# A change to a kernel

A Trainium2 kernel in raw Bass. Each change is traced through the code before it is run; then its result is given, and at the end why.

## The inputs

From the reference program:

~~~python
D_MODEL = 1024
BATCH = 1
SEQ = 512
DEPTH = 1
DEC_BATCH = 8
DEC_SEQ = 8
PAST_LEN = 256
PAGE_SIZE = 128
D_RNN = D_MODEL
LRU_BLOCKS = 16
LRU_BLOCK = D_RNN // LRU_BLOCKS
LRU_CONV = 4
LRU_C = 8.0
ATT_PATTERNS = ((128, 1), (512, 4), (2048, 16))
N_GROUPS = len(ATT_PATTERNS)
HEADS_PER_GROUP = 4
HEAD_DIM = 128
ATT_W = N_GROUPS * HEADS_PER_GROUP * HEAD_DIM
ATT_OUT = HEADS_PER_GROUP * HEAD_DIM
ATT_Q_BLOCK = 128
D_FF = 3 * D_MODEL
FFN_CONV = 3
N_IN = 2 * D_RNN + 3 * ATT_W + 2 * D_MODEL
IN_SPLITS = (D_RNN, 2 * D_RNN, 2 * D_RNN + ATT_W, 2 * D_RNN + 2 * ATT_W,
             2 * D_RNN + 3 * ATT_W, 2 * D_RNN + 3 * ATT_W + D_MODEL)
NORM_EPS = 1e-6
NEG_BIG = -1e30
kernel_name = 'hawk_dilated_swa_convffn_step'
~~~

The reference program's inputs, by name, type and shape:

~~~text
x_prompt: float32 [1, 512, 1024]
x_sample: float32 [8, 8, 1024]
state_lru_h: float32 [1, 8, 1024]
state_lru_conv: float32 [1, 8, 3, 1024]
cache_k_g0: float32 [1, 8, 128, 4, 128]
cache_v_g0: float32 [1, 8, 128, 4, 128]
cache_k_g1: float32 [1, 8, 256, 4, 128]
cache_v_g1: float32 [1, 8, 256, 4, 128]
cache_k_g2: float32 [1, 8, 256, 4, 128]
cache_v_g2: float32 [1, 8, 256, 4, 128]
state_ffn_conv: float32 [1, 8, 2, 6144]
norm1_g: float32 [1, 1024]
w_in: float32 [1, 1024, 8704]
conv_a_w: float32 [1, 4, 1024]
conv_a_b: float32 [1, 1024]
lru_wa: float32 [1, 16, 64, 64]
lru_ba: float32 [1, 1024]
lru_wx: float32 [1, 16, 64, 64]
lru_bx: float32 [1, 1024]
lru_lambda: float32 [1, 1024]
q_norm_g: float32 [1, 3, 128]
k_norm_g: float32 [1, 3, 128]
w_br_a: float32 [1, 1024, 1024]
w_br_b: float32 [1, 512, 1024]
w_out: float32 [1, 1024, 1024]
norm2_g: float32 [1, 1024]
w_up: float32 [1, 1024, 6144]
conv_f_w: float32 [1, 3, 6144]
conv_f_b: float32 [1, 6144]
w_down: float32 [1, 3072, 1024]
~~~

## The kernel

This version passes the check below. Parts that the changes do not touch are left out, as marked.

~~~python
from contextlib import ExitStack
import concourse.bass as bass
from concourse import mybir
F32 = mybir.dt.float32
F32R = mybir.dt.float32r
ALU = mybir.AluOpType
ACT = mybir.ActivationFunctionType
AX_X = mybir.AxisListType.X
P = 128
D = 1024
KT = D // P
SEQ = 512
NB, NT = 8, 8
NS = NB * NT
TOK = SEQ + NS
HALF = TOK // 2
PAST = 256
NG, NH, HD = 3, 4, 128
AW = NG * NH * HD
# ... lines 20 to 22 left out
XA0, GA0, Q0, K0, V0, GTA0, GTB0 = 0, D, 2 * D, 2 * D + AW, 2 * D + 2 * AW, 2 * D + 3 * AW, 3 * D + 3 * AW
# ... lines 24 to 26 left out
C_ID, C_ONE, C_EPS, C_PM = 0, P, 2 * P, 2 * P + 1
C_SM = C_PM + 9 * P
C_N = C_SM + 4 * P + NG * NS
V_CW, V_CB, V_BA, V_BX, V_LAM, V_N1, V_N2, V_SC, V_H0 = 0, 4, 5, 6, 7, 8, 9, 10, 34
V_N = 42
F_W, F_B, F_S, F_N = 0, 3, 4, 20
# ... lines 33 to 35 left out
LW = XW - XPAD
LS0 = XS0
UPAD, USEQ = 2, 2 + NT
US0 = UPAD + SEQ
UW = US0 + NB * USEQ
CW = UW - UPAD
NRAW, NSPL = 4, 2
U_LRU = 9 * NH
U_MRG = U_LRU + 2 * KT
# ... lines 45 to 49 left out
PPR = NPAIR // NRND
# ... lines 51 to 55 left out
def ffn_steps():
    for i in range(NPAIR):
        yield "up", i, 0
        for r in range(NRND):
            if i == min((r + 1) * PPR, NPAIR - 1):
# ... lines 61 to 69 stand in the diff
    w_br_b = t["w_br_b"][0].rearrange("(k p) n -> p k n", p=P)
    w_out = t["w_out"][0].rearrange("(k p) n -> p k n", p=P)
    w_up = t["w_up"][0].rearrange("(k p) n -> p k n", p=P)
    w_down = t["w_down"][0].rearrange("(k p) n -> p k n", p=P)
# ... lines 74 to 77 left out
    for hp in range(NH):
        for g in range(NG):
            for base in (K0, Q0):
                units.append(cols(w_in, base + (g * NH + hp) * HD))
        for g in range(NG):
            units.append(cols(w_in, V0 + (g * NH + hp) * HD))
    for c in range(KT):
        units += [cols(w_in, XA0 + c * P), cols(w_in, GA0 + c * P)]
    for m in range(KT):
        units += [cols(w_in, GTA0 + m * P), cols(w_in, GTB0 + m * P),
                  cols(w_br_b, m * P, 0, NH), cols(w_br_a, m * P)]
# ... lines 89 to 100 left out
    with ctx:
        def sb(name, shape, dt=F32, at=ctx):
            return at.enter_context(nc.sbuf_tensor(name, shape, dt))
# ... lines 104 to 114 left out
        h_hi = sb("h_hi", [P, KT, TOK], F32R)
        with ExitStack() as m:
            x_t = sb("x_t", [P, KT, TOK], at=m)
        h_lo = sb("h_lo", [P, KT, TOK], F32R)
        ident, ones = const[:, C_ID:C_ID + P], const[:, C_ONE:C_ONE + P]
# ... lines 120 to 133 left out
        att_hi = sb("att_hi", [P, NH, TOK], F32R, mid)
        att_lo = sb("att_lo", [P, NH, TOK], F32R, mid)
        with ExitStack() as m:
# ... lines 137 to 141 left out
            NKC = 6
            kc = sb("kc", [P, NKC, 4, HD], at=m)
            vc = sb("vc", [P, NB, 4, HD], at=m)
            kcT = sb("kcT", [P, 2, 4 * P], at=m)
            o_sb = sb("o_sb", [P, 2, HD], at=m)
            stat = sb("stat", [P, 4, 8], at=m)
            k_tok = sb("k_tok", [P, 5, NG, HD], at=m)
            v_tok = sb("v_tok", [P, 5, NG, HD], at=m)
# ... lines 150 to 200 left out
        ps = [ctx.enter_context(nc.psum_tensor(f"ps{i}", [P, 1024], F32)) for i in range(4)]
        acc = [p[:, :].rearrange("p (h n) -> p h n", h=2)[:, :, 0:HALF] for p in ps]
        NORM, TRN = 2, 3
# ... lines 204 to 209 left out
        acc_free = [sem("acc_free0"), sem("acc_free1")]
# ... lines 211 to 215 left out
        tok_ps, tok_ready = sem("tok_ps"), sem("tok_ready")
        kv_out = [sem(f"kv_out{i}") for i in range(2 * NG)]
        s_zero, q_dia_rdy = sem("s_zero"), sem("q_dia_rdy")
        sc_ps, sc_read, mx_ready, p_ready, pT_ps, pT_ready = (sem(x) for x in ("sc_ps", "sc_read", "mx_ready", "p_ready", "pT_ps", "pT_ready"))
        o_ps, r_ready, o_ready, at_ps, at_hi_rdy, at_ready = (sem(x) for x in ("o_ps", "r_ready", "o_ready", "at_ps", "at_hi_rdy", "at_ready"))
        kc_in = [sem(f"kc_in{i}") for i in range(NKC // 2)]
        vc_in = sem("vc_in")
        kcT_ps, kcT_used = sem("kcT_ps"), sem("kcT_used")
        kcT_rdy = [sem("kcT_rdy0"), sem("kcT_rdy1")]
# ... lines 225 to 230 left out
        root2_rdy, rinv2_rdy, xg2_hi, xg2_lo = (sem(x) for x in ("root2_rdy", "rinv2_rdy", "xg2_hi", "xg2_lo"))
        u_pad, f_link, cg_rdy, gl_rdy, cv_rdy, gm_rdy, g_hi_rdy, g_lo_rdy = (sem(x) for x in ("u_pad", "f_link", "cg_rdy", "gl_rdy", "cv_rdy", "gm_rdy", "g_hi_rdy", "g_lo_rdy"))
        fst_rdy, fst_ps, frow_rdy, f_out = sem("fst_rdy"), sem("fst_ps"), sem("frow_rdy"), sem("f_out")
        yt_ps, yt_rdy, y_out = sem("yt_ps"), sem("yt_rdy"), sem("y_out")
# ... lines 235 to 244 stand in the diff
            return ap.rearrange("p (r i) -> p i r", r=NCLS)
        def in_time(ap):
            return ap.rearrange("p (i r) -> p i r", r=NCLS)
        def seqs(ap, width):
            return ap.rearrange("p (b n) -> p b n", n=width)
        def taken(eng, u):
            eng.wait_ge(acc_free[u % 2], u // 2 + 1)
        block = ctx.enter_context(nc.Block())
        @block.sync
        def _(sp):
# ... lines 255 to 259 left out
            sp.dma_start(x_tok[0:NS, 4, :], t["x_sample"].rearrange("b t d -> (b t) d")).then_inc(xs_in, 16)
            for q in range(4):
                c = slice(q * D // 4, (q + 1) * D // 4)
# ... lines 263 to 271 left out
        def _(pool):
            for rows, name in ((slice(V_CW, V_CB), "conv_a_w"), (slice(V_CB, V_BA), "conv_a_b"),
# ... lines 274 to 276 left out
                src = t[name]
                pool.dma_start(nat_v[rows, :], src[0] if len(src.shape) == 3 else src).then_inc(s_nat, 16)
# ... lines 279 to 284 left out
            for c in range(1, KT, 2):
                pool.wait_ge(hn_hi, c + 1)
                pool.tensor_tensor(h_lo[:, c, :], hn[:, c % NHN, :], h_hi[:, c, :], ALU.subtract).then_inc(hn_lo[1], 1)
# ... lines 288 to 291 left out
            pool.wait_ge(acc_free[1], 1)
# ... lines 293 to 301 left out
            def load_k(hp, b):
                n = hp * NB + b
                if n >= NKC:
                    pool.wait_ge(kcT_ps, n - NKC + 2)
                cached(kc[:, n % NKC:n % NKC + 2, :, :], "k", hp, b, 2, kc_in[n % NKC // 2])
            def load_v(hp):
                if hp:
                    pool.wait_ge(o_ps, 5 * hp - 4)
                cached(vc[:, :, :, :], "v", hp, 0, NB, vc_in)
            for hp in range(NH):
                load_v(hp)
                for b in range(0, NKC, 2):
                    load_k(hp, b)
                for kv, buf in enumerate((k_tok, v_tok)):
                    for g in range(NG):
                        pool.wait_ge(tok_ready, hp * 6 + NG * kv + g + 1)
                        o_p, o_s = out[4 + 2 * g + kv][0, 0], out[13 + 2 * g + kv]
                        s = kv_out[2 * g + kv]
                        if g == 0:
                            dst = o_p[:, hp, :].rearrange("(i r) d -> i r d", r=NCLS)
                            pool.dma_start(dst, buf[P - SEQ // 16:P, 0:4, g, :]).then_inc(s, 16)
                        else:
                            dst = o_p[:, hp, :].rearrange("(i r) d -> i r d", r=NCLS)
                            pool.dma_start(dst, buf[:, 0:4, g, :]).then_inc(s, 16)
# ... lines 326 to 334 stand in the diff
            pool.wait_ge(gw_zero, 3)
            for buf, name in ((wa, "lru_wa"), (wx, "lru_wx")):
                src = t[name][0].rearrange("(c j) d e -> j d c e", j=2)
                for j in range(2):
                    pool.dma_start(buf[64 * j:64 * j + 64, :, 64 * j:64 * j + 64], src[j]).then_inc(gw_in, 16)
            for c in range(KT):
# ... lines 341 to 343 left out
                pool.tensor_tensor(a_2[:, :], a_a[:, :], a_a[:, :], ALU.mult).then_inc(a2_rdy, 1)
            pool.wait_ge(y_lo_rdy, KT)
            pool.dma_start(x_tok2[:, 0:4, :], t["x_prompt"][0].rearrange("(n p) d -> p n d", p=P)).then_inc(x2_in, 16)
            pool.dma_start(x_tok2[0:NS, 4, :], t["x_sample"].rearrange("b t d -> (b t) d")).then_inc(x2_in, 16)
# ... lines 348 to 352 left out
            for r in range(NRND):
                pool.wait_ge(frow_rdy, 4 * (r + 1))
                for half in range(2):
                    for q in range(2):
                        c0 = half * DFF + r * PPR * P + q * 4 * P
                        src = f_row[:, 2 * half + q, :]
                        pool.dma_start(out[10][0, 0, :, c0:c0 + 4 * P], src[0:2, :]).then_inc(f_out, 16)
                        pool.dma_start(out[19][0].rearrange("b s d -> (b s) d")[:, c0:c0 + 4 * P], src[2:18, :]).then_inc(f_out, 16)
            for m in range(KT):
# ... lines 362 to 364 left out
                pool.dma_start(out[1].rearrange("b t d -> (b t) d")[:, m * P:(m + 1) * P],
                               y_tok[0:NS, 4, m * P:(m + 1) * P]).then_inc(y_out, 16)
            for s in kv_out:
                pool.wait_ge(s, 32 * NH)
# ... lines 369 to 372 left out
        def _(pe):
            mm, tr = pe.matmul, pe.transpose
            def unit(u, x_hi, x_lo, ready=None, between={}):
                pe.wait_ge(lo_ready, u + 1)
                if u >= 2:
                    pe.wait_ge(acc_free[u % 2], u // 2)
                a, n = ps[u % 2], nkt[u]
                for k in range(n):
                    if k in between:
                        between[k]()
                    if ready:
                        ready(k)
                    for w, x in ((w_hi, x_hi), (w_hi, x_lo), (w_lo, x_hi)):
                        for h in range(2):
                            last = mm(a[:, 512 * h:512 * h + HALF], w[:, u % NSPL, k, :],
                                      x[:, k, HALF * h:HALF * (h + 1)],
                                      start=(k == 0 and x is x_hi and w is w_hi), stop=(k == n - 1 and w is w_lo))
                last.then_inc(unit_done, 1)
            def feature_sum(src, k, n):
                for h in range(2):
                    last = mm(ps[NORM][:, 512 * h:512 * h + HALF], ones, src[:, HALF * h:HALF * (h + 1)],
# ... lines 394 to 399 left out
            for c in range(KT):
                last = tr(ps[NORM][:, c * NS:(c + 1) * NS], x_tok[0:NS, 4, c * P:(c + 1) * P], ident[0:NS, 0:NS])
            last.then_inc(xs_ps, 1)
            def x_to_features(c):
# ... lines 404 to 406 left out
                for n in range(4):
                    last = tr(ps[TRN][:, 512 * (c % 2) + n * P:512 * (c % 2) + (n + 1) * P], x_tok[:, n, c * P:(c + 1) * P], ident)
                last.then_inc(x_ps, 1)
# ... lines 410 to 417 left out
            def vector_rows():
                pe.wait_ge(s_nat, 16 * 9)
                pe.wait_ge(x_copied, KT)
                for c in range(KT):
                    last = tr(ps[TRN][:, c * V_N:(c + 1) * V_N], nat_v[:, c * P:(c + 1) * P], ident[0:V_N, 0:V_N])
                last.then_inc(vt_ps, 1)
            def ffn_vector_rows():
                pe.wait_ge(s_nat_f, 48)
                pe.wait_ge(vt_ready, 1)
                for h in range(2):
                    for c in range(FT):
                        last = tr(ps[TRN][:, 512 * h + c * F_N:512 * h + (c + 1) * F_N],
                                  nat_f[:, (h * FT + c) * P:(h * FT + c + 1) * P], ident[0:F_N, 0:F_N])
                last.then_inc(vt_ps, 1)
            x_to_features(0)
            x_to_features(1)
            def qk_norm_sum(hp, j):
# ... lines 435 to 438 left out
                if hp and j == 0:
                    pe.wait_ge(sc_read, 5 * hp)
                feature_sum(qk_sq, 0, 1).then_inc(qk_sum, 1)
            def to_rows(hp, g, kv):
                n = hp * 6 + NG * kv + g
                if kv:
                    taken(pe, hp * 9 + 6 + g)
                else:
                    pe.wait_ge(qk_ready, hp * 6 + 2 * g + 1)
                if n:
                    pe.wait_ge(tok_ready, n)
                if hp and g == 0 and not kv:
                    pe.wait_ge(at_ready, 5 * hp)
# ... lines 452 to 460 stand in the diff
                    for p in range(2):
# ... lines 462 to 468 stand in the diff
            def cached_keys_T(hp, b):
                n = hp * NB + b
# ... lines 471 to 484 stand in the diff
                    if b == 0:
                        pe.wait_ge(q_dia_rdy, hp + 1)
                        continue
                    n = hp * NB + b - 1
                    pe.wait_ge(kcT_rdy[n % 2], n // 2 + 1)
                    for g, c0, cn in ((0, 0, P), (1, P, 2 * P), (2, 3 * P, P)):
                        last = mm(ps[2][0:NS, c0:c0 + cn], q_dia[:, g, (b - 1) * NS:b * NS], kcT[:, n % 2, c0:c0 + cn],
                                  start=(b == 1 and g == 0), stop=(b == NB), skip_group_check=True)
                    last.then_inc(kcT_used, 1)
                for g in range(NG):
                    last = mm(ps[2][0:NS, 512 + g * NS:512 + (g + 1) * NS], qT[:, g, SEQ:TOK], kT[:, g, SEQ:TOK],
                              start=True, stop=True)
                last.then_inc(sc_ps, 1)
            def probs_T(hp, i):
                e = hp * 5 + i
# ... lines 500 to 505 stand in the diff
                        last = tr(ps[TRN][:, n * P:(n + 1) * P], pr[:, n * P:(n + 1) * P], ident)
                else:
                    for n in range(4):
                        tr(ps[TRN][:, n * NS:(n + 1) * NS], pr[0:NS, n * P:(n + 1) * P], ident[0:NS, 0:NS])
                    for g in range(NG):
                        last = tr(ps[TRN][0:NS, 512 + g * NS:512 + (g + 1) * NS],
                                  pr[0:NS, 512 + g * NS:512 + (g + 1) * NS], ident[0:NS, 0:NS])
                last.then_inc(pT_ps, 1)
            def values(hp, i):
                e, r = hp * 5 + i, i - 1
                pe.wait_ge(pT_ready, e + 1)
                if e:
                    pe.wait_ge(o_ready, e)
                if i:
# ... lines 520 to 530 stand in the diff
                pe.wait_ge(o_ready, e + 1)
# ... lines 532 to 546 stand in the diff
                        if j in K_ROWS[lag]:
                            to_rows(hp, K_ROWS[lag].index(j), 0)
# ... lines 549 to 559 stand in the diff
                        start_step(KT)
                    elif j == 1:
                        unit(j, xg_hi, xg_lo)
                    elif j == 2:
                        unit(j, h_hi, h_lo, lambda k: (pe.wait_ge(hn_hi, k + 1), pe.wait_ge(hn_lo[k % 2], k // 2 + 1)),
                             {1: vector_rows, 3: norm_sum})
                    elif j == 3:
# ... lines 567 to 582 stand in the diff
                for i, w in enumerate((wa, wx)):
                    for h in range(2):
                        last = mm(ps[2 + i][:, 512 * h:512 * h + LW // 2], w[:, c, :],
# ... lines 586 to 593 stand in the diff
                unit(U_MRG + 4 * m + 1, h_hi, h_lo)
                unit(U_MRG + 4 * m + 2, att_hi, att_lo)
                if m == 0:
                    pe.wait_ge(y_hi_rdy, KT)
                    pe.wait_ge(y_lo_rdy, KT)
                unit(U_MRG + 4 * m + 3, y_hi, y_lo)
                if m == 0:
                    pe.wait_ge(gate_read, KT)
                    pe.wait_ge(lst_rdy, KT)
                    for c in range(KT):
                        last = tr(ps[2][0:36, c * P:(c + 1) * P], l_st[:, c, :], ident)
                    last.then_inc(lst_ps, 1)
            pe.wait_ge(lrow_rdy, 1)
            def x2_products(c):
                if c < KT:
# ... lines 609 to 612 left out
                    for n in range(4):
                        tr(ps[3][:, n * P:(n + 1) * P], x_tok2[:, n, c * P:(c + 1) * P], ident)
                    tr(ps[3][:, SEQ:TOK], x_tok2[0:NS, 4, c * P:(c + 1) * P], ident[0:NS, 0:NS]).then_inc(x2_ps, 1)
# ... lines 616 to 622 left out
            def state_rows(r):
                pe.wait_ge(fst_rdy, (r + 1) * PPR)
                for q in range(4):
                    if r and q == 0:
                        pe.wait_ge(frow_rdy, 4 * r)
                    for i in range(4):
                        last = tr(ps[2 + q // 2][0:18, 512 * (q % 2) + i * P:512 * (q % 2) + (i + 1) * P],
                                  f_st[:, 4 * q + i, :], ident)
                last.then_inc(fst_ps, 1)
            def y_rows(m):
# ... lines 633 to 639 left out
                tr(ps[3][0:NS, SEQ:SEQ + P], x2[:, m, SEQ:TOK], ident).then_inc(yt_ps, 1)
# ... lines 641 to 655 left out
        def _(act):
# ... lines 657 to 679 left out
            A(root[:, :].rearrange("p (h n) -> p h n", h=2), acc[NORM], ACT.Sqrt, scale=1.0 / D, bias=eps).then_inc(root_ready, 1)
            def first_qk(j):
                act.wait_ge(acc_free[j], 1)
# ... lines 683 to 688 left out
            for c in range(KT):
                act.wait_ge(hn_ready, c + 1)
                A(h_hi[:, c, :], hn[:, c % NHN, :], ACT.Copy).then_inc(hn_hi, 1)
# ... lines 692 to 701 left out
            def head_unit(hp, j):
# ... lines 703 to 706 left out
                if j < 6:
# ... lines 708 to 713 left out
                    g = (j % 2) * NG + j // 2
                    gain = gains[:, KT + g:KT + g + 1]
                    A(qk_gn[:, n % 2, :].rearrange("p (h n) -> p h n", h=2), a, ACT.Identity, scale=gain).then_inc(acc_free[u % 2], 1)
                else:
                    n = hp * 6 + j - NG
                    if j > 6:
                        act.wait_ge(tok_ps, n)
                    i0 = HALF // NCLS
                    vi = by_class(vT[:, 0:SEQ])
                    A(vi[:, 0:i0, :], in_time(ps[u % 2][:, 0:HALF]), ACT.Copy)
                    A(vi[:, i0:P, :], in_time(ps[u % 2][:, 512:512 + SEQ - HALF]), ACT.Copy)
                    A(vT[:, SEQ:TOK], ps[u % 2][:, 512 + SEQ - HALF:512 + HALF], ACT.Copy).then_inc(acc_free[u % 2], 1)
            def qk_root_of(hp, j):
# ... lines 727 to 729 left out
                    act.wait_ge(qk_rinv, n)
                A(qk_rt[:, :].rearrange("p (h n) -> p h n", h=2), acc[NORM], ACT.Sqrt, scale=1.0 / HD, bias=eps).then_inc(qk_root, 1)
            def rows_of(hp, g, kv):
                n = hp * 6 + NG * kv + g
# ... lines 734 to 742 stand in the diff
                rows, n = (P, 6 * P) if i else (NS, 4 * P + NG * NS)
                pr = prob[0:rows, e % 2, 0:n]
                A(pr, pr, ACT.Exp, bias=stat[0:rows, e % 4, 2:3], accum_out=stat[0:rows, e % 4, 3:4]).then_inc(p_ready, 1)
            def take_probs_T(hp, i):
                e = hp * 5 + i
                act.wait_ge(pT_ps, e + 1)
                if e:
                    act.wait_ge(o_ps, e)
                if i:
                    A(probT[:, :], ps[TRN][:, 0:6 * P], ACT.Copy).then_inc(pT_ready, 1)
                else:
                    act.wait_ge(s_zero, 2)
                    for n in range(4):
                        src = ps[TRN][:, n * NS:(n + 1) * NS]
                        A(diag(p_dia[:, n, :]), src.rearrange("p (b t) -> p b t", b=NB), ACT.Copy)
                    A(p_new[:, :], ps[TRN][0:NS, 512:512 + NG * NS], ACT.Copy).then_inc(pT_ready, 1)
# ... lines 759 to 777 stand in the diff
                    if j in K_ROWS[lag]:
                        rows_of(hp, K_ROWS[lag].index(j), 0)
                    if j >= 7:
                        rows_of(hp, j - 7, 1)
                    if lag == 1 or j >= 2:
# ... lines 783 to 798 stand in the diff
                if c:
                    act.wait_ge(y_rdy, c)
                gate = lambda i, dst: A(dst[:, :].rearrange("p (h n) -> p h n", h=2),
                                        ps[2 + i][:, :].rearrange("p (h n) -> p h n", h=2)[:, :, 0:LW // 2], ACT.Tanh,
# ... lines 803 to 808 left out
            def merge_unit(m, j):
# ... lines 810 to 812 left out
                if j < 2:
# ... lines 814 to 816 left out
                    A((sg_b if j else sg_a)[:, :].rearrange("p (h n) -> p h n", h=2), acc[u % 2], ACT.Sigmoid).then_inc(acc_free[u % 2], 1)
                if m and j == 0:
                    A(mg_hi[:, m - 1, :], mg_s[:, 0, :], ACT.Copy).then_inc(mg_hi_rdy, 1)
            def y_part(c):
                act.wait_ge(y_rdy, c + 1)
# ... lines 822 to 827 stand in the diff
                    if c >= 2:
                        act.wait_ge(lst_rdy, c - 1)
                    p_ = ps[u % 2]
                    A(xa[:, c % 2, XPAD:XPAD + HALF], p_[:, 0:HALF], ACT.Copy)
                    A(xa[:, c % 2, XPAD + HALF:XS0], p_[:, 512:512 + SEQ - HALF], ACT.Copy)
                    A(seqs(xa[:, c % 2, XS0:XW], XSEQ)[:, :, XPAD:XSEQ],
                      seqs(p_[:, 512 + SEQ - HALF:512 + HALF], NT), ACT.Copy).then_inc(acc_free[u % 2], 1)
                if c == KT:
                    hi_split(U_MRG + NSPL)
                if c:
                    gates(c - 1)
# ... lines 839 to 844 stand in the diff
                    act.wait_ge(m2_rdy, c)
                    A(a_s[:, :], a_s[:, :], ACT.Sqrt).then_inc(mul_rdy, 1)
                if c < KT:
# ... lines 848 to 850 left out
                    A(ga[:, c % 2, :].rearrange("p (h n) -> p h n", h=2), acc[u % 2], ACT.Gelu_apprx_tanh).then_inc(acc_free[u % 2], 1)
                if c:
                    y_part(c - 1)
            for m in range(KT):
                for j in range(0 if m else 1, 4):
                    merge_unit(m, j)
                if m == 0:
                    act.wait_ge(lst_ps, 1)
                    A(l_row[:, :], ps[2][0:36, :], ACT.Copy).then_inc(lrow_rdy, 1)
            act.wait_ge(mg_rdy, KT)
            A(mg_hi[:, KT - 1, :], mg_s[:, 0, :], ACT.Copy).then_inc(mg_hi_rdy, 1)
            for c in range(KT):
                act.wait_ge(x2_ps, c + 1)
                if c:
                    taken(act, U_OUT + c - 1)
                A(xs[:, :], ps[3][:, 0:TOK], ACT.Copy).then_inc(x2_cp, 1)
# ... lines 867 to 869 left out
                A(h_hi[:, c, :], x2[:, c, :], ACT.Identity, scale=vt[:, c, V_N2:V_N2 + 1]).then_inc(xg2_hi, 1)
# ... lines 871 to 873 left out
            A(root2[:, :].rearrange("p (h n) -> p h n", h=2), acc[NORM], ACT.Sqrt, scale=1.0 / D, bias=eps).then_inc(root2_rdy, 1)
# ... lines 875 to 877 left out
            def g_part(i):
# ... lines 879 to 882 left out
                A(g_hi[r % 2][:, i % PPR, :], gm[:, :], ACT.Copy).then_inc(g_hi_rdy, 1)
            def frows(r):
# ... lines 885 to 887 left out
                for q in range(4):
                    A(f_row[:, q, :], ps[2 + q // 2][0:18, 512 * (q % 2):512 * (q % 2) + 512], ACT.Copy).then_inc(frow_rdy, 1)
            def y_take(m):
                act.wait_ge(yt_ps, m + 1)
                A(y_tok[:, 0:4, m * P:(m + 1) * P], ps[3][:, 0:SEQ].rearrange("p (n d) -> p n d", n=4), ACT.Copy)
                A(y_tok[0:NS, 4, m * P:(m + 1) * P], ps[3][0:NS, SEQ:SEQ + P], ACT.Copy).then_inc(yt_rdy, 1)
# ... lines 894 to 907 left out
        def _(dve):
            STT, TT, TS = dve.scalar_tensor_tensor, dve.tensor_tensor, dve.tensor_scalar
# ... lines 910 to 918 left out
            for c in range(KT + 1):
                if c < KT:
                    dve.wait_ge(x_ps, c + 1)
                    dve.tensor_copy(x_t[:, c, 0:SEQ], ps[TRN][:, 512 * (c % 2):512 * (c % 2) + SEQ]).then_inc(x_copied, 1)
                if c:
                    dve.wait_ge(xg_hi_rdy, c)
                    STT(xg_lo[:, c - 1, :], x_t[:, c - 1, :], gains[:, c - 1:c], xg_hi[:, c - 1, :], ALU.mult, ALU.subtract).then_inc(xg_lo_rdy, 1)
# ... lines 926 to 931 left out
            def with_rms(j):
                dve.wait_ge(unit_done, j + 1)
                TT(qk_gn[:, j, :].rearrange("p (h n) -> p h n", h=2), acc[j],
                   rinv[:, :].rearrange("p (h n) -> p h n", h=2), ALU.mult).then_inc(acc_free[j], 1)
            with_rms(0)
            for c in range(KT):
# ... lines 938 to 940 left out
                STT(hn[:, c % NHN, :], x_t[:, c, :], gains[:, c:c + 1], rinv[:, :], ALU.mult, ALU.mult).then_inc(hn_ready, 1)
                if c % 2:
                    dve.wait_ge(hn_hi, c)
                    TT(h_lo[:, c - 1, :], hn[:, (c - 1) % NHN, :], h_hi[:, c - 1, :], ALU.subtract).then_inc(hn_lo[0], 1)
# ... lines 945 to 948 left out
            dve.tensor_copy(vt[:, :, :], ps[TRN][:, 0:KT * V_N].rearrange("p (c n) -> p c n", c=KT)).then_inc(vt_ready, 1)
            def softplus():
# ... lines 951 to 964 left out
                fixed(TT(sp_t[:, 1, :], sp_t[:, 1, :], sp4[:, 3, :], ALU.add), 8)
                fixed(TS(sp_t[:, 0, :], lam, -1.0, 0.0, ALU.mult, ALU.max), 9)
                fixed(TT(sp_t[:, 0, :], sp_t[:, 0, :], sp_t[:, 1, :], ALU.add), 10)
                TS(sp4[:, 0, :], sp_t[:, 0, :], 4.0, None, ALU.mult)
                TS(sp4[:, 1, :], sp_t[:, 0, :], -4.0, None, ALU.mult)
                TS(sp4[:, 2, :], vt[:, :, V_BA], 0.5, None, ALU.mult)
                TS(sp4[:, 3, :], vt[:, :, V_BX], 0.5, None, ALU.mult).then_inc(vt_ready, 1)
            def qk_scale(hp, j):
# ... lines 973 to 980 left out
                else:
                    dve.wait_ge(acc_free[u % 2], u // 2 + 1)
                dst = (qT if j % 2 else kT)[:, g, :]
# ... lines 984 to 990 stand in the diff
                if e >= 2:
                    dve.wait_ge(pT_ps, e - 1)
                if e >= 4:
                    dve.wait_ge(o_ready, e - 3)
                st = stat[:, e % 4, :]
                if i:
                    rows, n0, n1, m0, m1 = P, 4 * P, 2 * P, C_PM + (3 - r) * P, C_PM + 7 * P
                else:
                    rows, n0, n1, m0, m1 = NS, 4 * P, NG * NS, C_SM, C_SM + 4 * P
                for w, (s0, n, m) in enumerate(((0, n0, m0), (512, n1, m1))):
                    last = dve.tensor_tensor_reduce(prob[0:rows, e % 2, s0:s0 + n], sc[0:rows, s0:s0 + n],
                                                    const[0:rows, m:m + n], SCALE, -3e38, ALU.add, ALU.max,
                                                    st[0:rows, w:w + 1])
                last.then_inc(sc_read, 1)
                dve.wait_ge(sc_read, e + 1)
                dve.tensor_reduce(st[0:rows, 2:3], st[0:rows, 0:2], AX_X, ALU.max, negate=True).then_inc(mx_ready, 1)
            def normed(hp, i):
                e = hp * 5 + i
                rows = P if i else NS
                st = stat[0:rows, e % 4, :]
                dve.wait_ge(p_ready, e + 1)
                dve.reciprocal(st[:, 4:5], st[:, 3:4]).then_inc(r_ready, 1)
                dve.wait_ge(r_ready, e + 1)
# ... lines 1014 to 1029 stand in the diff
                    if hp or j >= 2:
                        lo_split(hp * 9 + j + NSPL)
                    if hp == 0 and j == 3:
                        dve.wait_ge(vt_ps, 2)
                        dve.tensor_copy(ft[:, :, :].rearrange("p (h c) n -> p h (c n)", h=2),
                                        ps[TRN][:, :].rearrange("p (h n) -> p h n", h=2)[:, :, 0:FT * F_N]).then_inc(vt_ready, 1)
# ... lines 1036 to 1041 left out
                for g in range(NG):
                    last = dve.tensor_copy(diag(q_dia[:, g, :]), qT[:, g, SEQ:TOK].rearrange("p (b t) -> p b t", b=NB))
                last.then_inc(q_dia_rdy, 1)
                for b in range(0, NB, 2):
                    n = hp * NB + b
# ... lines 1047 to 1057 stand in the diff
                link[0] += 1
                dve.wait_ge(l_link, link[0])
            for s in kv_out:
                dve.wait_ge(s, 32 * NH)
            dve.wait_ge(gw_zero, 3)
            def conv(c):
                u = U_LRU + 2 * c
# ... lines 1065 to 1069 left out
                dve.wait_ge(acc_free[u % 2], u // 2 + 1)
                linked(TS(y[:, :], x[:, 0:LW], v[:, V_CW:V_CW + 1], v[:, V_CB:V_CB + 1], ALU.mult, ALU.add))
                for i in (1, 2, 3):
                    ins = STT(y[:, :], x[:, i:i + LW], v[:, V_CW + i:V_CW + i + 1], y[:, :], ALU.mult, ALU.add)
# ... lines 1074 to 1078 left out
            def multiplier(c):
# ... lines 1080 to 1083 left out
                STT(a_s[:, :], a_2[:, :], 1.0, a_s[:, :], ALU.add, ALU.mult).then_inc(m2_rdy, 1)
            def recur(c):
# ... lines 1086 to 1088 left out
                linked(STT(l_u[:, :], g_i[:, :], 0.5, a_s[:, :], ALU.mult, ALU.mult))
# ... lines 1090 to 1093 left out
                linked(dve.tensor_tensor_scan(l_h[:, :], a_a[:, :], l_u[:, :], 0.0, ALU.mult, ALU.add))
                g_ = ga[:, c % 2, :]
                u = U_LRU + 2 * c + 1
                dve.wait_ge(acc_free[u % 2], u // 2 + 1)
                TT(l_y[:, 0:SEQ], l_h[:, 0:SEQ], g_[:, 0:SEQ], ALU.mult)
                hs = seqs(l_h[:, SEQ:LW], XSEQ)[:, :, XPAD:XSEQ]
                TT(seqs(l_y[:, SEQ:TOK], NT), hs, seqs(g_[:, SEQ:TOK], NT), ALU.mult).then_inc(y_rdy, 1)
                x = xa[:, c % 2, :]
                dve.tensor_copy(l_st[:, c, 0:3], x[:, XS0 - 3:XS0])
                dve.tensor_copy(seqs(l_st[:, c, 3:27], 3), seqs(x[:, XS0:XW], XSEQ)[:, :, XSEQ - 3:XSEQ])
                dve.tensor_copy(l_st[:, c, 27:28], l_h[:, SEQ - 1:SEQ])
                dve.tensor_copy(l_st[:, c, 28:36], hs[:, :, NT - 1]).then_inc(lst_rdy, 1)
                dve.wait_ge(y_hi_rdy, c + 1)
# ... lines 1107 to 1113 stand in the diff
                if c:
                    multiplier(c - 1)
                if c < KT:
                    lo_split(U_LRU + 2 * c + 1 + NSPL)
# ... lines 1118 to 1121 left out
            for m in range(KT):
                for j in range(4):
# ... lines 1124 to 1126 left out
                    if j == 0 and m:
                        dve.wait_ge(mg_hi_rdy, m)
                        TT(mg_lo[:, m - 1, :], mg_s[:, 0, :], mg_hi[:, m - 1, :], ALU.subtract).then_inc(mg_lo_rdy, 1)
                    if j >= 2:
                        dve.wait_ge(unit_done, u + 1)
                        taken(dve, U_MRG + 4 * m + 3 - j)
# ... lines 1133 to 1136 left out
                        TT(mg_s[:, 3 - j, :].rearrange("p (h n) -> p h n", h=2), acc[u % 2],
                           sg[:, :].rearrange("p (h n) -> p h n", h=2), ALU.mult).then_inc(acc_free[u % 2], 1)
                for j in (2, 3):
                    taken(dve, U_MRG + 4 * m + j)
                TT(mg_s[:, 0, :], mg_s[:, 0, :], mg_s[:, 1, :], ALU.add).then_inc(mg_rdy, 1)
            dve.wait_ge(mg_hi_rdy, KT)
            TT(mg_lo[:, KT - 1, :], mg_s[:, 0, :], mg_hi[:, KT - 1, :], ALU.subtract).then_inc(mg_lo_rdy, 1)
            dve.wait_ge(l_out, 64)
            for c in range(KT):
# ... lines 1146 to 1148 left out
                TT(x2[:, c, :].rearrange("p (h n) -> p h n", h=2), acc[u % 2],
                   xs[:, :].rearrange("p (h n) -> p h n", h=2), ALU.add).then_inc(acc_free[u % 2], 1)
                dve.wait_ge(xg2_hi, c + 1)
                STT(h_lo[:, c, :], x2[:, c, :], vt[:, c, V_N2:V_N2 + 1], h_hi[:, c, :], ALU.mult, ALU.subtract).then_inc(xg2_lo, 1)
# ... lines 1153 to 1163 left out
            def ffn_conv(i, j):
# ... lines 1165 to 1170 left out
                p_ = ps[u % 2]
# ... lines 1172 to 1182 left out
            def product(i):
# ... lines 1184 to 1194 left out
                for j, b in enumerate((ug, uv)):
                    x = b[:, i % 2, :]
                    dve.tensor_copy(f_st[:, j * PPR + q, 0:2], x[:, US0 - 2:US0])
                    last = dve.tensor_copy(seqs(f_st[:, j * PPR + q, 2:18], 2), seqs(x[:, US0:UW], USEQ)[:, :, USEQ - 2:USEQ])
# ... lines 1199 to 1255 left out
~~~

## The check

Each version is built for the chip and then run in the instruction-level simulator with its race detector on. The run must end, and the outputs must be finite and agree with the reference within bounds. A version can fail by a data race, a semaphore race, a deadlock, NaN or inf, wrong values, a read of memory that it has not written, or a refusal by the build. The simulator fills memory that was never written with NaN and refuses most reads of bytes that still belong to an earlier tile. The race detector takes semaphore waits and drains, with what follows from them, as order. Queue order serves between TensorE's matmuls and transposes, except in the row-tile case below; on another engine it does not order a compute instruction's write after an earlier compute instruction's read, whatever the distance. It also counts as data races, when nothing orders them, two engines on one PSUM bank and 32-partition quadrant, reads included; two matmuls from different row tiles of one tiling mode into one bank and quadrant; and two Pool instructions in which different Q7 cores both read or both write the same 16 partitions, the cores being counted from each operand's start partition. A wait on an engine's compute instruction covers its earlier compute instructions. Most reads of SBUF or PSUM bytes last written under another tensor's name are refused, padding included.

## Change 1, to the kernel above

~~~diff
--- before.py
+++ after.py
@@ -61,9 +61,12 @@
                 for m in range(KT):
                     yield "down", r, m
 K_ROWS = {1: (3, 5, 7), 2: (4, 6, 7)}
-ATT_PE = "S1 P0 S2 V0 P1 S3 V1 O0 P2 S4 V2 O1 P3 V3 O2 O3".split()
-ATT_ACT = "E0 P0 E1 E2 P1 E3 H0 P2 E4 H1 P3 H2 H3".split()
-ATT_DVE = "M0 M1 M2 N0 M3 N1 L0 M4 N2 L1 N3 L2 L3".split()
+ATT_PE = "S1 R2 P0 S2 V0 P1 S3 V1 O0 P2 S4 V2 O1 P3 O2".split()
+ATT_ACT = "E0 R2 P0 E1 E2 P1 E3 H0 P2 E4 H1 P3 H2".split()
+ATT_DVE = "M0 M1 M2 N0 M3 N1 L0 M4 N2 L1 L2".split()
+TAIL_PE = {0: {2: "V3", 4: "O3", 6: "P4"}, 1: {3: "V4", 6: "O4"}}
+TAIL_ACT = {0: "H3 P4".split(), 1: "H4".split()}
+TAIL_DVE = {0: "N3 L3".split(), 1: "N4 L4".split()}
 def build(nc, t):
     w_in = t["w_in"][0].rearrange("(k p) n -> p k n", p=P)
     w_br_a = t["w_br_a"][0].rearrange("(k p) n -> p k n", p=P)
@@ -235,10 +238,18 @@
         l_gr, ln_fix = sem("l_gr"), sem("ln_fix")
         def diag(row):
             return row.rearrange("p (b n) -> p b n", n=NS + NT)[:, :, 0:NT]
-        def o_bank(i):
-            return ps[TRN][:, 6 * P:7 * P] if i == 4 else ps[0][0:P if i else NS, 0:HD]
-        def oT_bank(i):
-            return ps[TRN][:, 7 * P:8 * P] if i == 4 else ps[0][:, 512:512 + (P if i else NS)]
+        def key_banks(hp):
+            return ps[1 - hp % 2]
+        def out_banks(hp):
+            return ps[hp % 2]
+        def row_banks(hp, g, kv):
+            return out_banks(hp) if kv and g == NG - 1 else ps[TRN]
+        def score_banks(hp, i):
+            return key_banks(hp) if i % 2 else ps[NORM]
+        def o_bank(hp, i):
+            return ps[TRN][:, 6 * P:7 * P] if i == 4 else out_banks(hp)[0:P if i else NS, 0:HD]
+        def oT_bank(hp, i):
+            return ps[TRN][:, 7 * P:8 * P] if i == 4 else out_banks(hp)[:, 512:512 + (P if i else NS)]
         def out_cols(buf, hp, i):
             return in_time(buf[:, hp, 0:SEQ])[:, :, i - 1] if i else buf[:, hp, SEQ:TOK]
         def by_class(ap):
@@ -326,9 +337,8 @@
                         pool.dma_start(o_s[0, :, :, hp, :].rearrange("b t d -> (b t) d"), buf[0:NS, 4, g, :]).then_inc(s, 16)
                 for b in range(NKC, NB, 2):
                     load_k(hp, b)
-            pool.wait_ge(at_ready, 5 * NH)
-            for s in kv_out:
-                pool.wait_ge(s, 32 * NH)
+            pool.wait_ge(o_ps, 5 * NH - 4)
+            pool.wait_ge(kcT_used, NH * NB)
             pool.memset(wa[:, :, :], 0.0).then_inc(gw_zero, 1)
             pool.memset(wx[:, :, :], 0.0).then_inc(gw_zero, 1)
             pool.memset(xa[:, :, 0:XPAD], 0.0).then_inc(gw_zero, 1)
@@ -452,9 +462,10 @@
                 elif n == 0:
                     pe.wait_ge(vt_ready, 2)
                 src = vT if kv else kT[:, g, :]
+                bank = row_banks(hp, g, kv)
                 for r in range(4):
-                    tr(ps[TRN][:, r * P:(r + 1) * P], src[:, r * P:(r + 1) * P], ident)
-                tr(ps[TRN][0:NS, SEQ:SEQ + P], src[:, SEQ:TOK], ident).then_inc(tok_ps, 1)
+                    tr(bank[:, r * P:(r + 1) * P], src[:, r * P:(r + 1) * P], ident)
+                tr(bank[0:NS, SEQ:SEQ + P], src[:, SEQ:TOK], ident).then_inc(tok_ps, 1)
             def scores(hp, i):
                 e, r = hp * 5 + i, i - 1
                 if i == 1:
@@ -462,7 +473,7 @@
                         pe.wait_ge(kcT_rdy[p], 4 * (hp + 1))
                 else:
                     pe.wait_ge(sc_read, e - 1)
-                rows, s = slice(r * P, (r + 1) * P), ps[2 - i % 2]
+                rows, s = slice(r * P, (r + 1) * P), score_banks(hp, i)
                 mm(s[:, 0:SEQ], qT[:, 0, rows], kT[:, 0, 0:SEQ], start=True, stop=True)
                 mm(s[:, SEQ:SEQ + P], qT[:, 1, rows], kT[:, 1, rows], start=True, stop=True)
                 mm(s[:, SEQ + P:SEQ + 2 * P], qT[:, 2, rows], kT[:, 2, rows], start=True, stop=True).then_inc(sc_ps, 1)
@@ -471,14 +482,12 @@
                 pe.wait_ge(kc_in[n % NKC // 2], 80 * (n // NKC + 1))
                 if n >= 2:
                     pe.wait_ge(kcT_rdy[n % 2], n // 2)
-                bank = ps[1][:, 512 * (b % 2):512 * (b % 2) + 512]
+                bank = key_banks(hp)[:, 512 * (b % 2):512 * (b % 2) + 512]
                 for i in range(4):
                     last = tr(bank[:, i * P:(i + 1) * P], kc[:, n % NKC, i, :], ident)
                 last.then_inc(kcT_ps, 1)
             def sample_scores(hp):
-                pe.wait_ge(tok_ready, 6 * hp + 6)
-                for p in range(2):
-                    pe.wait_ge(acc_free[p], (9 * hp + 9 + 1 - p) // 2)
+                taken(pe, 9 * hp + 7)
                 for b in range(NB + 1):
                     if b < NB:
                         cached_keys_T(hp, b)
@@ -500,6 +509,8 @@
                 pe.wait_ge(p_ready, e + 1)
                 if e:
                     pe.wait_ge(pT_ready, e)
+                if i == 0:
+                    pe.wait_ge(tok_ready, 6 * hp + 5)
                 pr = prob[:, e % 2, :]
                 if i:
                     for n in range(6):
@@ -520,11 +531,12 @@
                     srcs = [(probT[:, c * P:(c + 1) * P], v_tok[:, c, 0, :]) for c in range(4)]
                     srcs += [(probT[:, (3 + g) * P:(4 + g) * P], v_tok[:, r, g, :]) for g in (1, 2)]
                 else:
+                    pe.wait_ge(tok_ready, 6 * hp + 6)
                     pe.wait_ge(vc_in, 16 * (3 + NB) * (hp + 1))
                     srcs = [(p_dia[:, n, b * NS:(b + 1) * NS], vc[:, b, n, :]) for b in range(NB) for n in range(4)]
                     srcs += [(p_new[:, g * NS:(g + 1) * NS], v_tok[0:NS, 4, g, :]) for g in range(NG)]
                 for n, (p_, v_) in enumerate(srcs):
-                    last = mm(o_bank(i), p_, v_, start=(n == 0), stop=(n == len(srcs) - 1))
+                    last = mm(o_bank(hp, i), p_, v_, start=(n == 0), stop=(n == len(srcs) - 1))
                 last.then_inc(o_ps, 1)
             def out_T(hp, i):
                 e = hp * 5 + i
@@ -532,15 +544,18 @@
                 if e:
                     pe.wait_ge(at_ready, e)
                 n = P if i else NS
-                tr(oT_bank(i), o_sb[0:n, e % 2, :], ident[0:n, 0:n]).then_inc(at_ps, 1)
-            def last_item(hp, step):
-                (probs_T, values, out_T)[step](hp, 4)
+                tr(oT_bank(hp, i), o_sb[0:n, e % 2, :], ident[0:n, 0:n]).then_inc(at_ps, 1)
+            def attend(hp, step):
+                {"S": scores, "P": probs_T, "V": values, "O": out_T,
+                 "R": lambda hp, g: to_rows(hp, g, 1)}[step[0]](hp, int(step[1]))
+            def tail(hp, j, then={}):
+                rest = TAIL_PE.get(j, {}) if hp else {}
+                return {k: (lambda k=k: (attend(hp - 1, rest[k]) if k in rest else None, then[k]() if k in then else None))
+                        for k in {*rest, *then}}
             for hp in range(NH):
                 lag = 1 if hp else 2
                 for j in range(9):
                     def norm_sum():
-                        if hp and j < 3:
-                            last_item(hp - 1, j)
                         if lag <= j < lag + 6:
                             qk_norm_sum(hp, j - lag)
                     def rows():
@@ -549,11 +564,11 @@
                         if j >= 7:
                             to_rows(hp, j - 7, 1)
                     if hp and j == 0:
+                        pe.wait_ge(sc_read, 5 * hp - 1)
+                    if hp and j == 1:
                         pe.wait_ge(at_ready, 5 * hp - 1)
-                    if hp and j == 1:
-                        pe.wait_ge(sc_read, 5 * hp - 1)
                     if hp:
-                        unit(hp * 9 + j, h_hi, h_lo, None, {4: lambda: (norm_sum(), rows())})
+                        unit(hp * 9 + j, h_hi, h_lo, None, tail(hp, j, {4: norm_sum, 6: rows}))
                     elif j == 0:
                         unit(j, xg_hi, xg_lo, lambda k: (pe.wait_ge(xg_hi_rdy, k + 1), pe.wait_ge(xg_lo_rdy, k + 1)),
                              {c: (lambda c=c: start_step(c)) for c in range(KT)})
@@ -567,16 +582,13 @@
                         unit(j, h_hi, h_lo, None, {2: norm_sum, 7: ffn_vector_rows})
                     else:
                         unit(j, h_hi, h_lo, None, {2: norm_sum, 6: rows})
-                to_rows(hp, 2, 1)
                 sample_scores(hp)
                 for step in ATT_PE:
-                    {"S": scores, "P": probs_T, "V": values, "O": out_T}[step[0]](hp, int(step[1]))
-            for step in range(3):
-                last_item(NH - 1, step)
-            pe.wait_ge(at_ready, 5 * NH)
+                    attend(hp, step)
             def gate_products(c):
                 if c == 0:
                     pe.wait_ge(gw_in, 64)
+                    pe.wait_ge(at_ready, 5 * NH)
                 pe.wait_ge(xc_rdy, c + 1)
                 if c:
                     pe.wait_ge(gate_read, c)
@@ -586,8 +598,12 @@
                                   xc[:, c % 2, h * LW // 2:(h + 1) * LW // 2], start=True, stop=True)
                 last.then_inc(gate_ps, 1)
             for c in range(KT):
-                unit(U_LRU + 2 * c, h_hi, h_lo)
-                unit(U_LRU + 2 * c + 1, h_hi, h_lo)
+                if c == 0:
+                    pe.wait_ge(sc_read, 5 * NH - 1)
+                unit(U_LRU + 2 * c, h_hi, h_lo, None, tail(NH, 2 * c))
+                if c == 0:
+                    pe.wait_ge(at_ready, 5 * NH - 1)
+                unit(U_LRU + 2 * c + 1, h_hi, h_lo, None, tail(NH, 2 * c + 1))
                 gate_products(c)
             for m in range(KT):
                 unit(U_MRG + 4 * m, h_hi, h_lo)
@@ -734,9 +750,9 @@
                 act.wait_ge(tok_ps, n + 1)
                 if hp:
                     act.wait_ge(kv_out[2 * g + kv], 32 * hp)
-                buf = v_tok if kv else k_tok
-                A(buf[:, 0:4, g, :], ps[TRN][:, 0:SEQ].rearrange("p (r d) -> p r d", r=4), ACT.Copy)
-                A(buf[0:NS, 4, g, :], ps[TRN][0:NS, SEQ:SEQ + HD], ACT.Copy).then_inc(tok_ready, 1)
+                buf, bank = v_tok if kv else k_tok, row_banks(hp, g, kv)
+                A(buf[:, 0:4, g, :], bank[:, 0:SEQ].rearrange("p (r d) -> p r d", r=4), ACT.Copy)
+                A(buf[0:NS, 4, g, :], bank[0:NS, SEQ:SEQ + HD], ACT.Copy).then_inc(tok_ready, 1)
             def exps(hp, i):
                 e = hp * 5 + i
                 act.wait_ge(mx_ready, e + 1)
@@ -759,19 +775,23 @@
             def out_hi(hp, i):
                 e = hp * 5 + i
                 act.wait_ge(at_ps, e + 1)
-                A(out_cols(att_hi, hp, i), oT_bank(i), ACT.Copy).then_inc(at_hi_rdy, 1)
+                A(out_cols(att_hi, hp, i), oT_bank(hp, i), ACT.Copy).then_inc(at_hi_rdy, 1)
             def take_cached_T(hp, b):
                 n = hp * NB + b
                 act.wait_ge(kcT_ps, n + 1)
                 if n >= 2:
                     act.wait_ge(kcT_used, n - 1)
-                A(kcT[:, n % 2, :], ps[1][:, 512 * (b % 2):512 * (b % 2) + 512], ACT.Copy).then_inc(kcT_rdy[n % 2], 1)
+                A(kcT[:, n % 2, :], key_banks(hp)[:, 512 * (b % 2):512 * (b % 2) + 512], ACT.Copy).then_inc(kcT_rdy[n % 2], 1)
+            def attend(hp, step):
+                {"E": exps, "P": take_probs_T, "H": out_hi,
+                 "R": lambda hp, g: rows_of(hp, g, 1)}[step[0]](hp, int(step[1]))
+            def tail(hp, j):
+                for step in TAIL_ACT.get(j, ()):
+                    attend(hp - 1, step)
             for hp in range(NH):
                 for j in range(9):
-                    if hp and j == 0:
-                        take_probs_T(hp - 1, 4)
-                    if hp and j == 2:
-                        out_hi(hp - 1, 4)
+                    if hp:
+                        tail(hp, j)
                     lag = 1 if hp else 2
                     if lag <= j < lag + 6:
                         qk_root_of(hp, j - lag)
@@ -783,16 +803,12 @@
                         head_unit(hp, j)
                     if hp == 0 and j == 7:
                         softplus()
-                rows_of(hp, 2, 1)
                 for b in range(1, NB, 2):
                     take_cached_T(hp, b)
                 for step in ATT_ACT:
-                    {"E": exps, "P": take_probs_T, "H": out_hi}[step[0]](hp, int(step[1]))
-            take_probs_T(NH - 1, 4)
-            out_hi(NH - 1, 4)
+                    attend(hp, step)
             for s in kv_out:
                 act.wait_ge(s, 32 * NH)
-            act.wait_ge(at_ready, 5 * NH)
             act.wait_ge(kcT_used, NH * NB)
             def gates(c):
                 act.wait_ge(gate_ps, c + 1)
@@ -822,6 +838,7 @@
                 A(y_hi[:, c, :], l_y[:, :], ACT.Copy).then_inc(y_hi_rdy, 1)
             for c in range(KT + 1):
                 if c < KT:
+                    tail(NH, 2 * c)
                     u = U_LRU + 2 * c
                     hi_split(u + NSPL)
                     act.wait_ge(unit_done, u + 1)
@@ -839,6 +856,7 @@
                 if c == KT:
                     merge_unit(0, 0)
                 if c < KT:
+                    tail(NH, 2 * c + 1)
                     u += 1
                     hi_split(u + NSPL)
                 if c:
@@ -984,7 +1002,7 @@
                 TT(by_class(dst[:, 0:SEQ]), in_time(qk_gn[:, n % 2, 0:SEQ]), in_time(qk_ri[:, 0:SEQ]), ALU.mult)
                 TT(dst[:, SEQ:TOK], qk_gn[:, n % 2, SEQ:TOK], qk_ri[:, SEQ:TOK], ALU.mult).then_inc(qk_ready, 1)
             def mask_max(hp, i):
-                e, r, sc = hp * 5 + i, i - 1, ps[2 - i % 2]
+                e, r, sc = hp * 5 + i, i - 1, score_banks(hp, i)
                 dve.wait_ge(sc_ps, e + 1)
                 if e == 0:
                     dve.wait_ge(s_mask, 16)
@@ -1014,16 +1032,19 @@
                 dve.wait_ge(o_ps, e + 1)
                 if e >= 2:
                     dve.wait_ge(at_ps, e - 1)
-                TS(o_sb[0:rows, e % 2, :], o_bank(i), st[:, 4:5], None, ALU.mult).then_inc(o_ready, 1)
+                TS(o_sb[0:rows, e % 2, :], o_bank(hp, i), st[:, 4:5], None, ALU.mult).then_inc(o_ready, 1)
             def out_lo(hp, i):
                 dve.wait_ge(at_hi_rdy, hp * 5 + i + 1)
-                TT(out_cols(att_lo, hp, i), oT_bank(i), out_cols(att_hi, hp, i), ALU.subtract).then_inc(at_ready, 1)
+                TT(out_cols(att_lo, hp, i), oT_bank(hp, i), out_cols(att_hi, hp, i), ALU.subtract).then_inc(at_ready, 1)
+            def attend(hp, step):
+                {"M": mask_max, "N": normed, "L": out_lo}[step[0]](hp, int(step[1]))
+            def tail(hp, j):
+                for step in TAIL_DVE.get(j, ()):
+                    attend(hp - 1, step)
             for hp in range(NH):
                 for j in range(9):
-                    if hp and j == 1:
-                        normed(hp - 1, 4)
-                    if hp and j == 2:
-                        out_lo(hp - 1, 4)
+                    if hp:
+                        tail(hp, j)
                     lag = 1 if hp else 2
                     if lag <= j < lag + 6:
                         qk_scale(hp, j - lag)
@@ -1047,11 +1068,9 @@
                     dve.wait_ge(kcT_ps, n + 1)
                     if n >= 2:
                         dve.wait_ge(kcT_used, n - 1)
-                    dve.tensor_copy(kcT[:, n % 2, :], ps[1][:, 512 * (b % 2):512 * (b % 2) + 512]).then_inc(kcT_rdy[n % 2], 1)
+                    dve.tensor_copy(kcT[:, n % 2, :], key_banks(hp)[:, 512 * (b % 2):512 * (b % 2) + 512]).then_inc(kcT_rdy[n % 2], 1)
                 for step in ATT_DVE:
-                    {"M": mask_max, "N": normed, "L": out_lo}[step[0]](hp, int(step[1]))
-            normed(NH - 1, 4)
-            out_lo(NH - 1, 4)
+                    attend(hp, step)
             link = [0]
             def linked(ins):
                 ins.then_inc(l_link, 1)
@@ -1107,7 +1126,9 @@
                 TT(y_lo[:, c, :], l_y[:, :], y_hi[:, c, :], ALU.subtract).then_inc(y_lo_rdy, 1)
             for c in range(KT + 1):
                 if c < KT:
+                    tail(NH, 2 * c)
                     lo_split(U_LRU + 2 * c + NSPL)
+                    tail(NH, 2 * c + 1)
                     conv(c)
                 else:
                     lo_split(U_MRG + NSPL)
~~~

### Trace

**Step 1. Hunks.**
- Lists: R2 enters `ATT_PE` and `ATT_ACT`. Items V3, O3, P4, V4, O4 move to the TAIL tables.
- Bank helpers: `key_banks(hp)` = ps[1-hp%2], `out_banks(hp)` = ps[hp%2], plus `row_banks`, `score_banks`, `o_bank`, `oT_bank`.
- Pool: the waits before the `wa`/`wx`/`xa` memsets become o_ps 16 and kcT_used 32. The at_ready and kv_out waits go.
- PE `to_rows`, `scores`, `cached_keys_T`: banks renamed.
- PE `sample_scores`: the waits tok_ready 6hp+6 and both acc_free go; `taken(pe, 9*hp+7)` stands instead.
- PE `probs_T`/`values`: new tok_ready waits 6hp+5 and 6hp+6.
- PE head loop: waits at j=0 and j=1 swap, tails run inside units, and `to_rows(hp, 2, 1)` before `sample_scores` goes.
- PE LRU: at_ready 20 moves to `gate_products`, with tails in units 36 and 37.
- ACT: `rows_of(hp, 2, 1)` moves into the list, tails are added, the at_ready wait goes.
- DVE: tails are added, also before `conv(0)`.

**Step 2. Bank parity.** Unit 9hp+j uses ps[(hp+j)%2]. Unit 9hp+7 is on ps[1-hp%2], the key banks. Unit 9hp+8 is on the out banks. For hp=0: keys on ps[1], out on ps[0]. For hp=3: keys on ps[0], out on ps[1]. `taken(pe, 9*hp+7)` waits for the key banks' evacuation. `to_rows(hp, 2, 1)` does `taken(pe, hp * 9 + 6 + g)`, unit 9hp+8, before it writes the out banks. Both evacuations are covered.

**Step 3. Does V0 overwrite the R2 rows in the out banks?** `values(hp, 0)` waits tok_ready 6hp+6, which comes from ACT's second copy of R2. `probs_T(hp, 0)` waits 6hp+5 before writing ps[TRN], covering the row transpose V1. Those two waits order the PSUM reuse.

**Step 4. Next head's units.** Unit 9hp writes ps[hp%2], which is key_banks(hp-1). Its last readers are scores of items 1 and 3, and sc_read 5hp-1 counts items 0 to 3. For hp=1 that is 4. Unit 9hp+1 writes out_banks(hp-1), and at_ready 5hp-1 counts items 0 to 3. Item 4 lives in ps[TRN] columns 768:1024. K rows of the next head wait at_ready 5hp, so the parity swap matches the swapped waits.

**Step 5. Do the tails cycle?** hp=1, unit 9: V3 at k=2, O3 at k=4, P4 at k=6. DVE tail 0 is N3, L3; ACT tail 0 is H3, P4. N3 needs V3, O3 needs N3, H3 needs O3, L3 needs H3. Unit 10 waits at_ready 4, given by L3. Its lo split was index 10-2=8, done in head 0. V4 at k=3 needs P4's pT_ready; O4 at k=6 needs N4. The norm sum at k=4 waits sc_read 5, given by M4 inside `ATT_DVE`. Among PE, ACT and DVE the printed waits form a chain.

**Step 6. What did the removed `to_rows(hp, 2, 1)` feed?** It produced the sixth tok_ready of each head. Who else waits for it? Pool does: `pool.wait_ge(tok_ready, hp * 6 + NG * kv + g + 1)`. With hp=0, kv=1, g=2 that is tok_ready >= 6.

Before R2, head 0 gives K rows 0, 1, 2 (`K_ROWS[2]` = 4, 6, 7) and V rows 0, 1 (j=7, 8), a total of 5. The sixth comes from `rows_of(0, 2, 1)` alone, which waits tok_ps 6 from `to_rows(0, 2, 1)`. That is now R2 in `ATT_PE`, after `sample_scores(0)` and S1.

**Step 7. Can PE reach R2 while Pool is held at tok_ready 6?** Pool's order in head 0 is:
- `load_v(0)`;
- `load_k` for b = 0, 2, 4 (`range(0, NKC, 2)`, NKC=6);
- the six row groups, the last waiting tok_ready 6;
- only then `for b in range(NKC, NB, 2): load_k(hp, b)`, which is b=6.

PE in `sample_scores(0)` loops b to 8 and calls `cached_keys_T(0, b)`. Values of `kc_in[n % NKC // 2]` against 80*(n//NKC+1):
- b=0, 1: kc_in[0] >= 80, from load_k(0,0);
- b=2, 3: kc_in[1] >= 80;
- b=4, 5: kc_in[2] >= 80;
- b=6: n=6, kc_in[0] >= 160.

A pair load gives 80: `cached` is left out, but values wait 16*(3+NB) for vc, so two batches make 16*(3+2)=80. One load on kc_in[0] therefore leaves 80, and the second is load_k(0,6), still behind Pool's tok_ready wait.

**Step 8. Closing the circle.** PE waits kc_in[0] >= 160; that increment waits for Pool's issue of load_k(0,6); Pool waits tok_ready >= 6; ACT's R2 waits tok_ps 6; PE gives tok_ps 6 only after `sample_scores(0)`. Engine programs run in their written order, so Pool's semaphore wait holds everything behind it. Previously the row transpose stood before `sample_scores`, and that call even waited tok_ready 6hp+6, so Pool could pass. ACT stalls earlier in its own list too, at take_cached_T for b=7, since kcT_ps never reaches 8. DVE stalls at b=6. Nothing frees the circle, in head 0, on every schedule.

**Step 9. Could 160 come from elsewhere?** The printed callers of the K load are the two loops in the head loop. kc_in[0] gets n=8 wrong for help: load_k(1, 0) has n=8, slot 2, and lies later in Pool's order anyway. The question closes against the kernel.

**Step 10. Pool memsets.** They would follow V0 of head 3, while V1 to V4 and S3, S4 still run. Whether `wa`, `wx`, `xa` share bytes with `qT`, `v_tok` or `k_tok` depends on allocations left out, so nothing is concluded. They lie far beyond the stall.

**Step 11. Weighing.** The circle of steps 7 and 8 is certain and met in the first head, before any attention output. The possible aliasing at the LRU boundary is neither shown nor reached. The forecast is a deadlock: PE stands at kc_in[0] >= 160 and Pool at tok_ready >= 6.

Verdict before the run: it deadlocks (chance of passing: 3 in 100).

### Result

The version deadlocked.

~~~text
DeadlockException: Deadlock detected!
simulate(): machine quiescent with 5 timeline(s) still parked — deadlock:
  Core 0: PE waits for PL, PL waits for ACT, ACT waits for PE.
  Core 0: PE is stuck at I-1466 (EventSemaphore, just before kernel.py:487): kc_in0 (Sem164) is 80 and must be >= 160. PL I-458 (DMACopy, kernel.py:308) would add 16, but comes 2 instructions after I-455, where PL is stuck; 24 more instructions would add to it.
  Core 0: PL is stuck at I-455 (DMACopy, kernel.py:336): tok_ready (Sem143) is 5 and must be >= 6. ACT I-10603 (Activation, kernel.py:755) would add 1, but comes 5 instructions after I-10597, where ACT is stuck; 18 more instructions would add to it.
  Core 0: ACT is stuck at I-10597 (EventSemaphore, just before kernel.py:784): kcT_ps (Sem168) is 6 and must be >= 8. PE I-1470 (Matmult, kernel.py:487) would add 1, but comes 4 instructions after I-1466, where PE is stuck; 25 more instructions would add to it.
  Core 0: DVE is stuck at I-12101 (EventSemaphore, just before kernel.py:1071): kcT_ps (Sem168) is 6 and must be >= 7. PE I-1470 (Matmult, kernel.py:487) would add 1, but comes 4 instructions after I-1466, where PE is stuck; 25 more instructions would add to it.
  Core 0: SP is stuck at I-86 (DMACopy, kernel.py:269): lo_ready (Sem120) is 11 and must be >= 12. DVE I-12164 (TensorTensor, kernel.py:932) would add 1, but comes 47 instructions after I-12101, where DVE is stuck; 152 more instructions would add to it.
~~~

## Trying a fix

Steps 7 and 8 already found it. PE needs kc_in0 at 160 but has 80; the Pool load that adds more sits behind tok_ready >= 6. ACT, parked at kcT_ps 6 of 8, cannot reach R2. Moving the late K load before that sixth row wait breaks the circle and keeps R2 in place.

~~~diff
--- before.py
+++ after.py
@@ -326,4 +326,7 @@
                 for kv, buf in enumerate((k_tok, v_tok)):
                     for g in range(NG):
+                        if kv and g == NG - 1:
+                            for b in range(NKC, NB, 2):
+                                load_k(hp, b)
                         pool.wait_ge(tok_ready, hp * 6 + NG * kv + g + 1)
                         o_p, o_s = out[4 + 2 * g + kv][0, 0], out[13 + 2 * g + kv]
@@ -336,6 +339,4 @@
                             pool.dma_start(dst, buf[:, 0:4, g, :]).then_inc(s, 16)
                         pool.dma_start(o_s[0, :, :, hp, :].rearrange("b t d -> (b t) d"), buf[0:NS, 4, g, :]).then_inc(s, 16)
-                for b in range(NKC, NB, 2):
-                    load_k(hp, b)
             pool.wait_ge(o_ps, 5 * NH - 4)
             pool.wait_ge(kcT_used, NH * NB)
~~~

The moved load waits only for kcT_ps 8hp+2, which the first two cached transposes give without R2, and tok_ready 6hp+5 comes before `sample_scores`. Load order and counts on kc_in stay the same. The tails form a chain in the printed code. The main risk was hidden by the deadlock: the Pool memsets no longer wait for kv_out or at_ready, and their bytes depend on left-out allocations. Chance of passing: 77 in 100.

The patched version passed the check.

The pass confirms that head 0 and the later heads get past the circle, and that the memsets, which now wait only for `o_ps` and `kcT_used` (a risk resting on left-out allocations), raised no report; the patched version was not run on a chip. The patch cures the fault. It keeps `R2` and the tails, and gives up no overlap: the sixth row wait ends only after `sample_scores`, so after the load's own wait. The two hunks were run only together.

## Why change 1 failed

The deciding rule comes from the code and the message: each engine passes its waits in its written order, so a load written behind an unmet wait is never issued.

Before the change, `to_rows(hp, 2, 1)` stood before `sample_scores(hp)`, which itself waited for tok_ready 6hp+6. Pool could therefore always pass its sixth row wait and issue the late K load.

A chip would hang too (not run). The circle lies in the program's own semaphores, and the Trainium skill's page on debugging hangs names unsatisfiable semaphore waits as a cause.

The trace in hindsight. The forecast was right, and by the real cause. Steps 6 to 8 decided it, and they hold.

Step 7 inferred 80 per pair load while `cached` is left out; the message's value settles that. Step 8 also foresaw that ACT stops in `take_cached_T` before its own `R2`.

Step 10 rested on left-out allocations and claimed no fault. The patched version keeps `pool.wait_ge(o_ps, 5 * NH - 4)` and passed, so the check found no race there. The bank reasoning of steps 2 to 4 and the finding of step 5 that the tails form a chain agree with that pass.

To carry over. When a producer is moved later on its engine, list every other engine that waits for its semaphore, and check what each of them issues behind that wait. Here a Pool load stood behind the row wait, and PE needed that load before it reached the moved transpose.
